# A change to a kernel

A Trainium2 kernel in raw Bass. Each change is traced through the code before it is run; then its result is given, and at the end why.

## The inputs

From the reference program:

~~~python
D_MODEL = 1024
BATCH = 1
SEQ = 256
DEPTH = 2
CHUNK = 64
N_MIXERS = 2
N_SSM_LAYERS = (DEPTH + N_MIXERS - 1) // N_MIXERS
N_ATTN_LAYERS = DEPTH // N_MIXERS
SSM_GROUP = 16
SSM_GROUPS = D_MODEL // SSM_GROUP
SSM_STATE = 64
DT_MIN = 1e-3
DT_MAX = 1e-1
DIFF_HEAD_DIM = 64
DIFF_HEADS = D_MODEL // (2 * DIFF_HEAD_DIM)
V_HEAD_DIM = 2 * DIFF_HEAD_DIM
ROPE_THETA = 10000.0
Q_BLOCK = 128
N_EXPERT_GROUPS = 4
EXPERTS_PER_GROUP = 8
TOP_K = 2
D_EXPERT = D_MODEL // 4
EPS = 1e-6
kernel_name = "hybrid_s5_diffattn_hiermoe_stream"
_drawn_inputs = setup_inputs
def setup_inputs(seed: int = 0) -> dict:
    key = jax.random.key(seed)
    ks = jax.random.split(key, 32)
    f32 = jnp.float32
    def nrm(k, shape, scale):
        return jax.random.normal(k, shape, f32) * scale
    NA, NB, L = N_SSM_LAYERS, N_ATTN_LAYERS, DEPTH
    G, P, HG = SSM_GROUPS, SSM_STATE, SSM_GROUP
    NG, NE, F = N_EXPERT_GROUPS, EXPERTS_PER_GROUP, D_EXPERT
    D = D_MODEL
    n_idx = jnp.arange(P, dtype=f32)
    return {
        'x': nrm(ks[0], (BATCH, SEQ, D), 1.0),
        'norm_mix_g': 1.0 + nrm(ks[1], (L, D), 0.02),
        'norm_ffn_g': 1.0 + nrm(ks[2], (L, D), 0.02),
        'final_norm_g': 1.0 + nrm(ks[3], (D,), 0.02),
        'ssm_w_in': nrm(ks[4], (NA, D, D), D ** -0.5),
        'ssm_lam_re': -0.5 + nrm(ks[5], (NA, G, P), 0.01),
        'ssm_lam_im': math.pi * n_idx + nrm(ks[6], (NA, G, P), 0.01),
        'ssm_log_dt': jax.random.uniform(ks[7], (NA, G), f32, math.log(DT_MIN), math.log(DT_MAX)),
        'ssm_b_re': nrm(ks[8], (NA, G, P, HG), (0.5 / HG) ** 0.5),
        'ssm_b_im': nrm(ks[9], (NA, G, P, HG), (0.5 / HG) ** 0.5),
        'ssm_c_re': nrm(ks[10], (NA, G, HG, P), (0.5 / P) ** 0.5),
        'ssm_c_im': nrm(ks[11], (NA, G, HG, P), (0.5 / P) ** 0.5),
        'ssm_d': nrm(ks[12], (NA, D), 1.0),
        'ssm_w_glu': nrm(ks[13], (NA, D, 2 * D), D ** -0.5),
        'attn_w_qkv': nrm(ks[14], (NB, D, 3 * D), D ** -0.5),
        'attn_lambda_q1': nrm(ks[15], (NB, DIFF_HEAD_DIM), 0.1),
        'attn_lambda_k1': nrm(ks[16], (NB, DIFF_HEAD_DIM), 0.1),
        'attn_lambda_q2': nrm(ks[17], (NB, DIFF_HEAD_DIM), 0.1),
        'attn_lambda_k2': nrm(ks[18], (NB, DIFF_HEAD_DIM), 0.1),
        'attn_subln_g': 1.0 + nrm(ks[19], (NB, V_HEAD_DIM), 0.02),
        'attn_w_o': nrm(ks[20], (NB, D, D), D ** -0.5),
        'moe_w_router_group': nrm(ks[21], (L, D, NG), D ** -0.5),
        'moe_b_router_group': nrm(ks[22], (L, NG), 0.01),
        'moe_w_router_expert': nrm(ks[23], (L, D, NG, NE), D ** -0.5),
        'moe_b_router_expert': nrm(ks[24], (L, NG, NE), 0.01),
        'moe_w_gate': nrm(ks[25], (L, NG, NE, D, F), D ** -0.5),
        'moe_w_up': nrm(ks[26], (L, NG, NE, D, F), D ** -0.5),
        'moe_w_down': nrm(ks[27], (L, NG, NE, F, D), F ** -0.5),
    }
def setup_inputs(seed=0):
    import zlib
    import numpy as np
    out = dict(_drawn_inputs(seed))
    spreads = {}
    factors = {'final_norm_g': 3.013, 'ssm_lam_re': 8.0, 'attn_subln_g': 3.108}
    for name, (base, spread) in spreads.items():
        noise = np.random.default_rng([zlib.crc32(name.encode()), seed]).standard_normal(out[name].shape)
        drawn = base * np.exp(spread * noise) if base else spread * noise
        out[name] = __import__('jax').numpy.asarray(drawn.astype(out[name].dtype))
    for name, factor in factors.items():
        out[name] = (out[name] * factor).astype(out[name].dtype)
    return out
~~~

## The kernel

This version passes the check below. Parts that the changes do not touch are left out, as marked.

~~~python
import math
from contextlib import ExitStack
import numpy as np
import concourse.bass as bass
from concourse import mybir
F32 = mybir.dt.float32
I32 = mybir.dt.int32
BF16 = mybir.dt.bfloat16
ALU = mybir.AluOpType
ACT = mybir.ActivationFunctionType
AX = mybir.AxisListType
P = 128
D = 1024
T = 256
TT = T // P
KD = D // P
EPS = 1e-6
# ... lines 18 to 22 left out
SEG = 8
# ... lines 24 to 27 left out
E = NG * NE
QE = 4
NQ = E // QE
SLOTS = 32
# ... lines 32 to 47 stand in the diff
C_UPTO = C_STEP + NQ * 7
C_TURN = C_UPTO + 9 * 8
# ... lines 50 to 71 stand in the diff
    ang = np.arange(T, dtype=np.float32)[:, None] * inv[None, :]
    cos, sin = np.cos(ang).astype(np.float32), np.sin(ang).astype(np.float32)
    rope = np.concatenate([cos, cos, -sin, sin], axis=1).reshape(TT, P, 128)
    for tt in range(TT):
        c[:, C_ROPE + 128 * tt:C_ROPE + 128 * (tt + 1)] = rope[tt]
    c[:, C_STEP:C_STEP + NQ * 7] = np.tile(SLOTS * np.arange(1, 8), NQ)
# ... lines 78 to 80 left out
def spread(ap, axis, n):
    a = ap.unsqueeze(axis)
    shape = list(a.shape)
    shape[axis] = n
    return a.to_broadcast(shape)
def build(nc, a, out):
    with ExitStack() as ctx:
# ... lines 88 to 90 left out
        def sem(name):
            return ctx.enter_context(nc.semaphore(name))
        ring = sb("ring", [P, UNITS, UNIT])
        x = sb("x", [P, TT, D])
        xr = sb("xr", [P, TT, KD, P])
        hT = sb("hT", [P, KD, T])
        gains = sb("gains", [P, 2, D])
        con = sb("con", [P, C_N])
        wr = sb("wr", [P, 2, KD, NG + E])
        rb = sb("rb", [P, 2, NG + E])
        small = sb("small", [P, 64])
        cum = [sb(f"cum{l}", [P, 17], I32) for l in range(2)]
# ... lines 103 to 110 stand in the diff
        W2 = part(4096, 8192).rearrange("p (i r c) -> p i r c", i=2, r=PAIRS)
        X = part(12288, 64 * M).rearrange("p (i l r h) -> p i l r h", i=2, l=SEG, r=PAIRS)
# ... lines 113 to 153 left out
        GLU_OUT = (4, 6, 0, 2)
# ... lines 155 to 161 stand in the diff
        sel = part(o, 128).bitcast(BF16).rearrange("p (a s) -> p a s", a=TT)
        o += 128
        scw = part(o, 256).rearrange("p (a s) -> p a s", a=TT)
# ... lines 165 to 171 left out
        o += 512
# ... lines 173 to 179 stand in the diff
        o += 72
        slot1 = part(o, 72).rearrange("p (a e) -> p a e", a=TT)
# ... lines 182 to 188 stand in the diff
        items = part(o, 2 * ITEMS + NQ).bitcast(I32)
        o += 2 * ITEMS + NQ
# ... lines 191 to 199 left out
        at = part(9216, 512)
# ... lines 201 to 206 left out
        atT = gains[:, 0, :].rearrange("p (b n) -> p b n", b=2)
        groups = [(0, 0, 4, 4, 6, 7, 0), (0, 4, 4, 4, 6, 7, 0),
# ... lines 209 to 221 stand in the diff
        cleared, half_clear = sem("cleared"), sem("half_clear")
# ... lines 223 to 229 stand in the diff
        state = sem("state")
        y_done, gelu_ready, g_turned, g_ready = (sem(n) for n in ("y_done", "gelu_ready", "g_turned", "g_ready"))
        glu_done, sig_ready, glu_prod = sem("glu_done"), sem("sig_ready"), sem("glu_prod")
        logits_done, gate_sub, gate_exp, mask_ready, pos_done, cum_ready = (
            sem(n) for n in ("logits_done", "gate_sub", "gate_exp", "mask_ready", "pos_done", "cum_ready"))
        sel_ready, scw_ready, gathered, xg_ready = (sem(n) for n in ("sel_ready", "scw_ready", "gathered", "xg_ready"))
        gate_done, gu_done, sil_ready, hid_ready, turned = (
            sem(n) for n in ("gate_done", "gu_done", "sil_ready", "hid_ready", "turned"))
        down_done, y0_ready, y1_ready, scat0, scat1 = (
            sem(n) for n in ("down_done", "y0_ready", "y1_ready", "scat0", "scat1"))
        back_ready, x_new = sem("back_ready"), sem("x_new")
        qkv_done, qkv_kept, v_kept, qk_turned, qkT_ready = (
            sem(n) for n in ("qkv_done", "qkv_kept", "v_kept", "qk_turned", "qkT_ready"))
        lam_sum, lam_exp = sem("lam_sum"), sem("lam_exp")
        scores_done, peak_ready, exp_ready, att_ready, att_turned, attT_ready, av_done = (
            sem(n) for n in ("scores_done", "peak_ready", "exp_ready", "att_ready", "att_turned", "attT_ready", "av_done"))
        osq, ovar, oroot, o_ready, o_turned, oT_ready, wo_done = (
            sem(n) for n in ("osq", "ovar", "oroot", "o_ready", "o_turned", "oT_ready", "wo_done"))
# ... lines 248 to 255 stand in the diff
        def landing(i):
            slot, _, count = plan[i]
# ... lines 258 to 274 left out
        def inputs_kept(copy, o, b):
            src = ps[:, 2 * (o % 2) + b, :].rearrange("p (r i l h) -> p i l r h", r=4, i=2, l=SEG)
            pr = slice(OCT * o + 4 * b, OCT * o + 4 * b + 4)
            for i in range(2):
                copy(X[:, i, 0, pr, 1:SEG], src[:, i, SEG - 1, :, 0:SEG - 1])
                ins = copy(X[:, i, 1:SEG, pr, :], src[:, i, 0:SEG - 1, :, :])
            return ins
# ... lines 282 to 299 stand in the diff
                sp.dma_start(rb[:, l, 0:NG], a["moe_b_router_group"][l].partition_broadcast(P)).then_inc(s_router, 16)
                sp.dma_start(rb[:, l, NG:], a["moe_b_router_expert"][l].rearrange("g e -> (g e)").partition_broadcast(P)).then_inc(s_router, 16)
            def whole(l, q, j):
                i = unit(l, q, j)
                here, _ = landing(i)
                name = ("moe_w_gate", "moe_w_up", "moe_w_down")[j // 2]
# ... lines 306 to 312 stand in the diff
                c0 = 1024 * half + 512 * c
                sp.dma_start(win[u], src[:, :, c0:c0 + 512]).then_inc(landed[u], 16)
            sp.wait_ge(u_done, 4)
            glu(0, 0)
            sp.wait_ge(u_done, 8)
            glu(1, 0)
            sp.wait_ge(v_done, 8)
# ... lines 320 to 326 left out
            sp.wait_ge(g_turned, 4)
            whole(0, 0, 2)
            whole(0, 0, 3)
            sp.wait_ge(glu_done, 3)
            whole(0, 0, 4)
            whole(0, 0, 5)
            sp.wait_ge(glu_done, 4)
            whole(0, 1, 0)
# ... lines 335 to 342 stand in the diff
                    if c < 6:
                        sp.wait_ge(qkv_done, 7 + c)
                    else:
                        sp.wait_ge(wo_done, c - 3)
                    return
                at = last if last < 6 * NQ else last - 6 * NQ - 8
# ... lines 349 to 356 left out
                else:
                    sp.wait_ge(down_done, through[l, q] * 2 + 1)
# ... lines 359 to 361 left out
            for c in range(8):
                freed(unit(0, NQ, c))
                if c < 6:
# ... lines 365 to 370 stand in the diff
                    sp.wait_ge(wo_done, 4)
                whole(1, i // 6, i % 6)
            for tt in range(TT):
                sp.wait_ge(final_ready, tt + 1)
                sp.dma_start(out[0, tt * P:(tt + 1) * P, :], xr[:, tt, :, :].rearrange("p k q -> p (k q)")).then_inc(out_done, 16)
# ... lines 376 to 383 stand in the diff
            def clear(v, pieces):
# ... lines 385 to 387 left out
                ins.then_inc(cleared, 1)
# ... lines 389 to 402 left out
            for o in range(PAIRS // OCT):
# ... lines 404 to 406 left out
                for i in range(2):
# ... lines 408 to 415 left out
                    pool_link(ins, n + 4)
# ... lines 417 to 437 stand in the diff
                act.dma_start(dst, src).then_inc(s, 16)
            dma(lam[:, 0, :], a["ssm_lam_re"][0].rearrange("(r g) p -> r (g p)", g=2), s_lam)
            dma(lam[:, 1, :], a["ssm_lam_im"][0].rearrange("(r g) p -> r (g p)", g=2), s_lam)
            dma(small[0:32, 0:2], a["ssm_log_dt"][0].rearrange("(r g) -> r g", g=2), s_lam)
            dma(drep[0:8, :], a["ssm_d"][0].rearrange("(c p) -> c p", p=P), s_d)
# ... lines 443 to 448 stand in the diff
                    if tt == 0:
                        act.wait_ge(scat1, first)
                    elif i == 2:
                        act.wait_ge(x_new, 1)
                    square(tt, total_S[tt])
                act.wait_ge(var_ready, VARS[i])
# ... lines 455 to 462 stand in the diff
            def root_tile(i, tt):
                act.wait_ge(var_ready, VARS[i] + tt)
# ... lines 465 to 488 stand in the diff
            act.wait_ge(cleared, 2)
            for i in range(2):
                for g in range(2):
                    h = slice(64 * g, 64 * g + 64)
                    act.activation(Cb[h, i, :, 16 * g:16 * g + 16], ps[h, 4 + i, :].rearrange("p (r c) -> p r c", r=PAIRS),
                                   ACT.Copy, scale=(-1.0 if i else 1.0)).then_inc(c_ready, 1)
            act.wait_ge(bbar_ready, 1)
            act.wait_ge(cleared, 6)
# ... lines 497 to 573 left out
            def gates(turn_no):
                act.wait_ge(glu_done, turn_no + 1)
# ... lines 576 to 581 stand in the diff
            root_tile(1, 0)
# ... lines 583 to 585 left out
            act.activation(small[:, 40:41], con[:, C_TURN:C_TURN + 1], ACT.Sqrt)
            square_tile(1, 4)
# ... lines 588 to 602 stand in the diff
                for q in range(NQ):
# ... lines 604 to 632 left out
            def soft(g):
                b, _, heads, sbank, _, _, _ = groups[g]
# ... lines 635 to 698 left out
        def _(dve):
            count = [0]
            def link(ins):
                count[0] += 1
                ins.then_inc(dstep, 1)
                dve.wait_ge(dstep, count[0])
            TTo, TS, STT, RED = dve.tensor_tensor, dve.tensor_scalar, dve.scalar_tensor_tensor, dve.tensor_reduce
            def norm(i):
                dve.wait_ge(squares, 2 * i + 2)
# ... lines 708 to 736 stand in the diff
            TTo(two(L(2)), two(L(0)), dtb, ALU.mult).then_inc(er_ready, 1)
# ... lines 738 to 748 left out
            link(TS(L(6), V(1), PI_IN, -PI_IN, ALU.min, ALU.max))
# ... lines 750 to 766 stand in the diff
            link(TTo(V(2), L(4), L(6), ALU.mult))
            link(TS(V(3), V(1), -1.0, None, ALU.add))
# ... lines 769 to 868 left out
            def carries(half):
                rs = slice(16 * half, 16 * half + 16)
                at = lambda h: X[:, :, 0, rs, h]
# ... lines 872 to 902 left out
            def gated(turn_no):
                n = GLU_ORDER[turn_no]
                tt, c = n % 2, n // 2
# ... lines 906 to 916 stand in the diff
                link(STT(tmp, tmp, -16.0, spread(con[:, C_SLOT:C_SLOT + n], 1, TT), ALU.mult, ALU.add))
                link(RED(least, tmp, AX.X, ALU.min))
                link(TTo(dst, tmp, spread(least, 2, n), ALU.is_equal))
            def moe(l):
# ... lines 921 to 923 left out
                dve.wait_ge(s_router, 128)
# ... lines 925 to 1056 left out
            def rotate(tt, c):
# ... lines 1058 to 1065 left out
                src = ps[:, c if tt == 0 else c % 2, :].rearrange("p (h n) -> p h n", h=8)
# ... lines 1067 to 1072 left out
            def peak(g):
                b, _, heads, sbank, _, _, _ = groups[g]
# ... lines 1075 to 1083 left out
            def combine(g):
                b, _, heads, _, _, _, _ = groups[g]
# ... lines 1086 to 1137 left out
            var_tile(3, 0)
# ... lines 1139 to 1168 stand in the diff
                if tt == TT - 1:
                    ins.then_inc(logits_done, 1)
            for first in (turned, down_done, scat0, scat1):
                pe.sem_inc(first, 1)
            pe.wait_ge(s_con, 16)
            turn(0)
            def inputs(c):
                if c % 4 == 0:
                    pe.wait_ge(landed[c // 4], 16)
# ... lines 1178 to 1187 stand in the diff
            def turn_params():
                pe.wait_ge(lam_ready, 1)
                pe.wait_ge(s_d, 16)
                for n in range(4):
                    pe.transpose(lam_ps[:, n, :], lam2[:, n + 1, :], ident[0:32, 0:32]).then_inc(lam_psum, 1)
                pe.transpose(ps[:, 3, 192:200], drep[0:8, :], ident[0:8, 0:8]).then_inc(lam_psum, 1)
                pe.wait_ge(s_bc, 64)
# ... lines 1195 to 1201 left out
            def turn_w1(o, i):
# ... lines 1203 to 1209 left out
                done = {(0, 1): 2, (1, 0): 4, (1, 1): 6, (2, 0): 8, (3, 0): 10, (3, 1): 14}
# ... lines 1211 to 1265 left out
            def y(o):
# ... lines 1267 to 1275 left out
                for r in range(OCT):
                    for i in range(2):
                        ins = mm(rows(r), Xs[o][:, i, r, :], W2[:, i, OCT * o + r, :], start=False, stop=(i == 1),
                                 skip_group_check=True)
# ... lines 1280 to 1309 left out
            turn_g(3)
# ... lines 1311 to 1323 stand in the diff
                            for i in range(3):
                                ins = mm(ps[:, 4 + k // 4, P * (k % 4):P * (k % 4) + P], parts[i][:, tt, k, :], sel[:, tt, :],
# ... lines 1326 to 1328 left out
                def wait_landed(q, j):
                    for e in range(2):
                        here, count = landing(unit(l, q, j + e))
                        pe.wait_ge(here, count)
                    return [slot_of(unit(l, q, j + e)) for e in range(2)]
                def project_pair(q, j, done):
                    slots = wait_landed(q, j)
# ... lines 1336 to 1342 stand in the diff
                    pe.wait_ge(scw_ready, 2 * n + 2 * l + 2)
                    pe.wait_ge(hid_ready, n + 2)
                    for tt in range(TT):
                        pe.transpose(ps[:, 7, 256 + P * tt:256 + P * tt + P], scw[:, tt, :], ident)
                    for k in range(2):
# ... lines 1348 to 1354 stand in the diff
                    n0, passes = passes_of(pe, l, q)
                    with pe.Fori(0, passes) as p:
# ... lines 1357 to 1364 left out
                        slots = wait_landed(q, 4)
                        pe.wait_ge(back_ready, n + 1)
                        for half in range(2):
                            for k in range(2):
# ... lines 1369 to 1375 stand in the diff
                            pe.wait_ge(y_here, n + 1)
                            for tt in range(TT):
# ... lines 1378 to 1394 stand in the diff
                slot = slot_of(unit(0, NQ, c))
                pe.wait_ge(*landing(unit(0, NQ, c)))
# ... lines 1397 to 1415 left out
            def scores(g):
                b, h0, heads, sbank, _, _, _ = groups[g]
# ... lines 1418 to 1434 left out
            def values(g):
                b, h0, heads, _, _, obank, col = groups[g]
# ... lines 1437 to 1455 left out
            def out_proj(n, bank):
                b, c = n // 2, n % 2
                slot = slot_of(unit(0, NQ, 6 + c))
                pe.wait_ge(*landing(unit(0, NQ, 6 + c)))
                pe.wait_ge(oT_ready, 2 * b + 2)
                if n:
                    pe.wait_ge(mixed, 4 + min(n, 2))
                for k in range(KD):
# ... lines 1464 to 1470 stand in the diff
            project(0, 2)
# ... lines 1472 to 1513 left out
            out_proj(2, 2)
# ... lines 1515 to 1524 stand in the diff
        'attn_lambda_k1', 'attn_lambda_q2', 'attn_lambda_k2', 'attn_subln_g', 'attn_w_o', 'moe_w_router_group',
# ... lines 1526 to 1537 left out
~~~

## The check

Each version is built for the chip and then run in the instruction-level simulator with its race detector on. The run must end, and the outputs must be finite and agree with the reference within bounds. A version can fail by a data race, a semaphore race, a deadlock, NaN or inf, wrong values, a read of memory that it has not written, or a refusal by the build. The simulator fills memory that was never written with NaN and refuses most reads of bytes that still belong to an earlier tile.

## Change 1, to the kernel above

~~~diff
--- before.py
+++ after.py
@@ -32,16 +32,18 @@
 MAXPASS = T // SLOTS
 UNIT = 4096
 UNITS = 6
-SLOTN = 9
+SLOTN = 10
 TURNS = (4, 5, 6, 7, 0, 1, 3, 2)
 LATE = 8
-DENSE = (2, 2, 1, 1, 0, 0, 0, 0, 0)
+SPLIT = 9
+DENSE = (2, 2, 1, 1, 0, 0, 0, 0, 0, 0)
 ITEMS = 32
 NO = -1.0e30
 C_ID = 0
 C_BEFORE = C_ID + P
-C_ONES = C_BEFORE + P
-C_SLOT = C_ONES + P
+C_ONES = C_BEFORE + P // 2
+C_MINUS = C_ONES + P // 2
+C_SLOT = C_MINUS + P // 2
 C_SKIP = C_SLOT + T + SLOTS
 C_ROPE = C_SKIP + PC
 C_STEP = C_ROPE + TT * 4 * 32
@@ -50,22 +52,24 @@
 C_N = C_TURN + 1
 def slot_plan():
     dense = range(6 * NQ, 6 * NQ + 16)
-    order, used, plan = [(s, None) for s in TURNS] + [(LATE, None)], list(DENSE), []
+    order, used, plan = [(s, None) for s in TURNS] + [(LATE, None), (SPLIT, None)], list(DENSE), []
     for i in range(2 * 6 * NQ + 8):
-        at = next(n for n, (s, _) in enumerate(order) if not (s == LATE and i in dense))
+        at = next(n for n, (s, _) in enumerate(order) if not (s == LATE and i in dense) and not (s == SPLIT and i >= 6 * NQ))
         if i == 6 * NQ + 16:
             at = next(n for n, (s, _) in enumerate(order) if s == LATE)
         slot, last = order.pop(at)
         used[slot] += 1
-        plan.append((slot, last, 16 * used[slot]))
+        plan.append((slot, last, (32 if slot == SPLIT else 16) * used[slot]))
         order.append((slot, i))
     return plan
 def constants():
     c = np.zeros((P, C_N), np.float32)
     i = np.arange(P)
     c[:, C_ID:C_ID + P] = np.eye(P)
-    c[:, C_BEFORE:C_BEFORE + P] = i[:, None] < i[None, :]
-    c[:, C_ONES:C_ONES + P] = 1.0
+    ones = np.full((P, P), 0x3F80, np.uint16)
+    c[:, C_BEFORE:C_ONES] = (ones * (i[:, None] < i[None, :])).astype(np.uint16).view(np.float32)
+    c[:, C_ONES:C_MINUS] = ones.view(np.float32)
+    c[:, C_MINUS:C_SLOT] = (np.eye(P) * 0xBF80).astype(np.uint16).view(np.float32)
     c[:, C_SLOT:C_SKIP] = np.arange(1, T + SLOTS + 1)
     c[:, C_SKIP:C_SKIP + PC] = i[:, None] % PC == np.arange(PC)[None, :]
     inv = np.float32(10000.0) ** (-np.arange(0, DH, 2, dtype=np.float32) / np.float32(DH))
@@ -103,8 +107,9 @@
         work = sb("work", [P, 18560])
         ps = ctx.enter_context(nc.psum_tensor("ps", [P, 8, 512], F32))
         ident = con[:, C_ID:C_ID + P]
-        before = con[:, C_BEFORE:C_BEFORE + P]
-        ones = con[:, C_ONES:C_ONES + P]
+        before = con[:, C_BEFORE:C_ONES].bitcast(BF16)
+        ones = con[:, C_ONES:C_MINUS].bitcast(BF16)
+        minus = con[:, C_MINUS:C_SLOT].bitcast(BF16)
         def part(off, n):
             return work[:, off:off + n]
         Fw = part(0, 4096).rearrange("p (r c) -> p r c", r=PAIRS)
@@ -155,7 +160,7 @@
         GLU_ORDER = (0, 2, 1, 3)
         TURN_AT = {1: (4, 6), 3: (0, 6)}
         VARS = (1, 2, 4, 5, 7)
-        TURNED = (1, 2, 4, 5)
+        TURNED = (4, 5, 7, 8)
         o = 0
         xg = part(o, 1024).rearrange("p (k s) -> p k s", k=KD)
         o += 1024
@@ -173,7 +178,10 @@
         lowest = part(o, 1024)
         o += 1024
         parts = [v.bitcast(BF16).rearrange("p (a k q) -> p a k q", a=TT, k=KD)
-                 for v in (hT[:, 0:4, :].rearrange("p k t -> p (k t)"), hT[:, 4:8, :].rearrange("p k t -> p (k t)"), lowest)]
+                 for v in (xr[:, 0, :, :].rearrange("p k q -> p (k q)"), xr[:, 1, :, :].rearrange("p k q -> p (k q)"), lowest)]
+        scales = part(3072, 2 * P).rearrange("p (a n) -> p a n", a=TT)
+        gq = part(18400, 4 * KD).rearrange("p (i k) -> p i k", i=4)
+        BACK = ((4, 3), (6, 7))
         yy = part(o, 1024)
         o += 1024
         lg = part(o, 72).rearrange("p (a n) -> p a n", a=TT)
@@ -182,7 +190,7 @@
         o += 72
         comb = part(o, 72).rearrange("p (a e) -> p a e", a=TT)
         o += 72
-        msk = part(o, 64).rearrange("p (a e) -> p a e", a=TT)
+        msk = part(o, 32).bitcast(BF16).rearrange("p (a e) -> p a e", a=TT)
         o += 64
         rt = part(o, 512)
         o += 512
@@ -209,13 +217,14 @@
                   (1, 0, 2, 0, 4, 6, 0), (1, 2, 2, 2, 4, 6, 256), (1, 4, 2, 0, 4, 7, 0), (1, 6, 2, 2, 4, 7, 256)]
         exps = [8, 16, 20, 24, 28, 32]
         s_d = sem("d_in")
-        s_con, s_x, s_lam, s_bc, s_router, s_gain0, s_gain, s_att = (
-            sem(n) for n in ("con_in", "x_in", "lam_in", "bc_in", "router_in", "gain0_in", "gain_in", "att_in"))
+        s_con, s_x, s_lam, s_bc, s_router, s_gain0, s_gains, s_gain, s_att = (
+            sem(n) for n in ("con_in", "x_in", "lam_in", "bc_in", "router_in", "gain0_in", "gains_in", "gain_in", "att_in"))
         landed = [sem(f"landed{u}") for u in range(SLOTN)]
         out_done = sem("out_done")
         dstep, pstep = sem("dve_steps"), sem("pool_steps")
         squares, var_ready, root_ready, normed = (sem(n) for n in ("squares", "var_ready", "root_ready", "normed"))
-        hT_psum, hT_ready = sem("hT_psum"), sem("hT_ready")
+        hT_psum, hT_ready, hT_late = sem("hT_psum"), sem("hT_ready"), sem("hT_late")
+        h_back, p0_ready, p1_ready, r1_done, r2_done = (sem(n) for n in ("h_back", "p0_ready", "p1_ready", "r1_done", "r2_done"))
         mixed = sem("mixed")
         dt_ready, er_ready, arg_ready, sin_ready = (sem(n) for n in ("dt_ready", "er_ready", "arg_ready", "sin_ready"))
         lam_ready, lam_psum, c_psum, c_ready = (sem(n) for n in ("lam_ready", "lam_psum", "c_psum", "c_ready"))
@@ -223,7 +232,7 @@
         u_done, u4_ready = sem("u_done"), sem("u4_ready")
         w1_ready, w1_first, w2_ready, w1_turned, w1T_ready = (
             sem(n) for n in ("w1_ready", "w1_first", "w2_ready", "w1_turned", "w1T_ready"))
-        part_ready, rest_ready = sem("part_ready"), sem("rest_ready")
+        part_ready = sem("part_ready")
         k_done, k_ready, f_ready, v_done = (sem(n) for n in ("k_done", "k_ready", "f_ready", "v_done"))
         v_kept_x, v_kept_late = sem("v_kept_x"), sem("v_kept_late")
         bbar_ready, block_b, pow_ready = sem("bbar_ready"), sem("block_b"), sem("pow_ready")
@@ -248,8 +257,10 @@
         final_ready = sem("final_ready")
         places = [ring[:, u, :] for u in range(UNITS)] + [part(10208, UNIT), part(10208 + UNIT, UNIT), part(6112, UNIT)]
         win = [v.rearrange("p (k n) -> p k n", k=KD) for v in places]
-        pairs = [v.rearrange("p (e k f) -> p e k f", e=2, k=KD) for v in places]
-        downs = [v.rearrange("p (e k n) -> p e k n", e=2, k=2) for v in places]
+        halves = [(v[:, 0:UNIT // 2], v[:, UNIT // 2:UNIT]) for v in places]
+        halves.append((gains[:].rearrange("p a n -> p (a n)"), hT[:].rearrange("p k t -> p (k t)")))
+        pairs = [[v.rearrange("p (k f) -> p k f", k=KD) for v in both] for both in halves]
+        downs = [[v.rearrange("p (k n) -> p k n", k=2) for v in both] for both in halves]
         plan = slot_plan()
         def slot_of(i):
             return plan[i][0]
@@ -282,18 +293,21 @@
         block = ctx.enter_context(nc.Block())
         @block.sync
         def _(sp):
-            sp.dma_start(x[:], a["x"].rearrange("b (a p) d -> p (b a) d", p=P)).then_inc(s_x, 16)
+            for tt in range(TT):
+                sp.dma_start(x[:, tt, :], a["x"][0, tt * P:(tt + 1) * P, :]).then_inc(s_x, 16)
             sp.dma_start(con[:], a["con"]).then_inc(s_con, 16)
             def columns(i, w, c0, kp):
                 u = i if i < UNITS else slot_of(i)
                 src = w.rearrange("(p k) n -> p k n" if kp else "(k p) n -> p k n", k=KD)
                 sp.dma_start(win[u], src[:, :, c0:c0 + 512]).then_inc(landed[u], 16)
-            sp.dma_start(gains[:, 0, :], a["norm_mix_g"][0].partition_broadcast(P)).then_inc(s_gain0, 16)
+            sp.dma_start(gq[:, 0, :], a["norm_mix_g"][0].rearrange("(q k) -> q k", k=KD)).then_inc(s_gain0, 16)
             columns(0, a["ssm_w_in"][0], 0, True)
             for i, n in enumerate(("re", "im")):
                 sp.dma_start(Bn[:, i, :, :], a["ssm_b_" + n][0].rearrange("(r g) p h -> (g p) r h", g=2)).then_inc(s_bc, 16)
                 sp.dma_start(Cn[:, i, :, :], a["ssm_c_" + n][0].rearrange("(c g) h p -> (g h) c p", g=8)).then_inc(s_bc, 16)
             columns(1, a["ssm_w_in"][0], 512, True)
+            for i, g in ((1, a["norm_ffn_g"][0]), (2, a["norm_mix_g"][1]), (3, a["norm_ffn_g"][1])):
+                sp.dma_start(gq[:, i, :], g.rearrange("(q k) -> q k", k=KD)).then_inc(s_gains, 16)
             for l in range(2):
                 sp.dma_start(wr[:, l, :, 0:NG], a["moe_w_router_group"][l].rearrange("(p k) n -> p k n", k=KD)).then_inc(s_router, 16)
                 sp.dma_start(wr[:, l, :, NG:], a["moe_w_router_expert"][l].rearrange("(p k) g e -> p k (g e)", k=KD)).then_inc(s_router, 16)
@@ -306,7 +320,11 @@
                 w = a[name][l].rearrange("g e r c -> (g e) (r c)")
                 e0 = QE * q + 2 * (j % 2)
                 src = w[e0:e0 + 2, :].rearrange("e (p n) -> p e n", p=P)
-                sp.dma_start(places[slot_of(i)].rearrange("p (e n) -> p e n", e=2), src).then_inc(here, 16)
+                if slot_of(i) == SPLIT:
+                    for e in range(2):
+                        sp.dma_start(halves[SPLIT][e], src[:, e, :]).then_inc(here, 16)
+                else:
+                    sp.dma_start(places[slot_of(i)].rearrange("p (e n) -> p e n", e=2), src).then_inc(here, 16)
             def glu(half, c):
                 u = GLU_AT[half][c]
                 src = a["ssm_w_glu"][0].rearrange("(k p) n -> p k n", k=KD)
@@ -335,8 +353,10 @@
             whole(0, 1, 1)
             through = {}
             def freed(i):
-                last = plan[i][1]
+                slot, last, _ = plan[i]
                 if last is None:
+                    if slot == SPLIT:
+                        sp.wait_ge(h_back, 4)
                     return
                 if 6 * NQ <= last < 6 * NQ + 8:
                     c = last - 6 * NQ
@@ -365,6 +385,8 @@
                     columns(unit(0, NQ, c), a["attn_w_qkv"][0], 512 * c, True)
                 else:
                     columns(unit(0, NQ, c), a["attn_w_o"][0], 512 * (c - 6), False)
+            sp.wait_ge(x_new, 2)
+            sp.dma_start(gains[:, 1, :], a["final_norm_g"].partition_broadcast(P)).then_inc(s_gain, 16)
             for i in range(6 * NQ):
                 freed(unit(1, 0, i))
                 if i == 8:
@@ -376,8 +398,6 @@
             sp.wait_ge(out_done, 32)
         @block.gpsimd
         def _(pool):
-            def gain(i, src):
-                pool.dma_start(gains[:, i % 2, :], src.partition_broadcast(P)).then_inc(s_gain, 16)
             def pool_link(ins, n):
                 ins.then_inc(pstep, 1)
                 pool.wait_ge(pstep, n)
@@ -417,21 +437,6 @@
                     n += 4
                 pool.sem_inc(w2_ready, 1)
             clear(part(0, 4096), 4)
-            pool.wait_ge(y_done, 4)
-            gain(1, a["norm_ffn_g"][0])
-            def split(l):
-                for i in range(2):
-                    pool.wait_ge(part_ready, 3 * l + i + 1)
-                    pool.tensor_tensor(xr[:], xr[:], parts[i], ALU.subtract).then_inc(rest_ready, 1)
-            split(0)
-            for i, g in ((2, a["norm_mix_g"][1]), (3, a["norm_ffn_g"][1]), (4, a["final_norm_g"])):
-                pool.wait_ge(s_gain, 16 * (i - 1))
-                pool.wait_ge(normed, 2 * (i - 1))
-                if i == 4:
-                    pool.wait_ge(mixed, 8)
-                gain(i, g)
-            split(1)
-            pool.wait_ge(s_gain, 64)
         @block.scalar
         def _(act):
             def dma(dst, src, s):
@@ -443,6 +448,14 @@
             def square(tt, src):
                 act.activation(xr[:, tt, :, :].rearrange("p k q -> p (k q)"), src, ACT.Square,
                                accum_out=small[:, 8 + tt:9 + tt]).then_inc(squares, 1)
+            def keep_turned(i, banks):
+                for b in range(2):
+                    if i == 0:
+                        act.wait_ge(hT_psum, b + 1)
+                    for k in (2 * b, 2 * b + 1):
+                        ins = act.activation(hT[:, k, :], ps[:, banks + b, 256 * (k % 2):256 * (k % 2) + 256], ACT.Copy,
+                                             scale=gq[:, i, k:k + 1])
+                    ins.then_inc(hT_ready, 1)
             def norm(i, first):
                 act.activation(small[:, 40:41], con[:, C_TURN:C_TURN + 1], ACT.Sqrt)
                 for tt in range(TT):
@@ -455,8 +468,7 @@
                 act.activation(small[:, 12:14], small[:, 10:12], ACT.Sqrt).then_inc(root_ready, 1)
                 if i < 4:
                     act.wait_ge(hT_psum, TURNED[i])
-                    for b in range(4):
-                        act.copy(hT[:, 2 * b:2 * b + 2, :].rearrange("p k t -> p (k t)"), ps[:, 4 + b, :]).then_inc(hT_ready, 1)
+                    keep_turned(i, 4)
             def square_tile(tt, added):
                 act.wait_ge(mixed, added)
                 square(tt, x[:, tt, :])
@@ -465,24 +477,25 @@
                 act.activation(small[:, 12 + tt:13 + tt], small[:, 10 + tt:11 + tt], ACT.Sqrt).then_inc(root_ready, 1)
             def keep_tile(i, tt):
                 act.wait_ge(hT_psum, TURNED[i] + tt)
-                for b in range(2):
-                    act.copy(hT[:, 4 * b:4 * b + 4, tt * P:(tt + 1) * P],
-                             ps[:, TURN_AT[i][tt] + b, :].rearrange("p (k t) -> p k t", k=4)).then_inc(hT_ready, 1)
+                for k in range(4):
+                    ins = act.activation(hT[:, k, tt * P:(tt + 1) * P], ps[:, TURN_AT[i][tt], P * k:P * k + P], ACT.Copy,
+                                         scale=gq[:, i, k:k + 1])
+                ins.then_inc(hT_ready, 1)
+            act.activation(small[:, 40:41], small[:, 41:42], ACT.Sqrt)
+            act.wait_ge(s_x, 32)
+            for tt in range(TT):
+                square(tt, x[:, tt, :])
+            act.wait_ge(var_ready, 1)
+            act.activation(small[:, 12:14], small[:, 10:12], ACT.Sqrt).then_inc(root_ready, 1)
             act.wait_ge(s_lam, 48)
             act.activation(small[0:32, 2:4], small[0:32, 0:2], ACT.Exp).then_inc(dt_ready, 1)
             act.wait_ge(er_ready, 1)
             act.activation(lam[:, 4, :], lam[:, 2, :], ACT.Exp).then_inc(sin_ready, 1)
-            act.wait_ge(s_x, 16)
-            for tt in range(TT):
-                square(tt, x[:, tt, :])
-            act.wait_ge(var_ready, 1)
-            act.activation(small[:, 12:14], small[:, 10:12], ACT.Sqrt).then_inc(root_ready, 1)
+            act.wait_ge(s_gain0, 16)
+            keep_turned(0, 0)
             act.wait_ge(arg_ready, 1)
             act.activation(lam[:, 5, :], lam[:, 5, :], ACT.Sin).then_inc(sin_ready, 1)
             act.activation(lam[:, 6, :], lam[:, 6, :], ACT.Sin).then_inc(sin_ready, 1)
-            act.wait_ge(hT_psum, 1)
-            for b in range(4):
-                act.copy(hT[:, 2 * b:2 * b + 2, :].rearrange("p k t -> p (k t)"), ps[:, b, :]).then_inc(hT_ready, 1)
             act.wait_ge(c_psum, 1)
             for i in range(2):
                 act.copy(Cc[:, i, :, :].rearrange("p r c -> p (r c)"), ps[:, 4 + i, :]).then_inc(c_ready, 1)
@@ -576,6 +589,7 @@
                 if turn_no >= 1:
                     act.wait_ge(mixed, turn_no)
                 act.activation(sig[:, 0, :], ps[:, GLU_OUT[GLU_ORDER[turn_no]] + 1, :], ACT.Sigmoid).then_inc(sig_ready, 1)
+            act.wait_ge(s_gains, 48)
             gates(0)
             gates(1)
             square_tile(0, 2)
@@ -588,15 +602,23 @@
             root_tile(1, 1)
             keep_tile(1, 1)
             def moe(l):
-                act.wait_ge(logits_done, l + 1)
-                act.copy(parts[0], xr[:]).then_inc(part_ready, 1)
+                act.activation(small[:, 40:41], small[:, 41:42], ACT.Exp)
+                banks = [(tt, b) for tt in range(TT) for b in range(2)]
+                def keep_part(i, done, counter, n):
+                    tt, b = banks[n]
+                    act.wait_ge(done, 4 * l + n + 1)
+                    act.copy(parts[i][:, tt, 4 * b:4 * b + 4, :].rearrange("p k q -> p (k q)"), ps[:, BACK[tt][b], :]).then_inc(counter, 1)
                 act.wait_ge(gate_sub, 2 * l + 1)
                 act.activation(rt[:, 8:16], rt[:, 8:16], ACT.Exp).then_inc(gate_exp, 1)
+                keep_part(0, h_back, p0_ready, 0)
                 act.wait_ge(gate_sub, 2 * l + 2)
                 act.activation(rt[:, 128:144], rt[:, 128:144], ACT.Exp).then_inc(gate_exp, 1)
-                for i in range(2):
-                    act.wait_ge(rest_ready, 2 * l + i + 1)
-                    act.copy(parts[i + 1], xr[:]).then_inc(part_ready, 1)
+                for n in range(1, 4):
+                    keep_part(0, h_back, p0_ready, n)
+                for n in range(4):
+                    keep_part(1, r1_done, p1_ready, n)
+                for n in range(4):
+                    keep_part(2, r2_done, part_ready, n)
                 act.wait_ge(cum_ready, l + 1)
                 act.wait_ge(gathered, 2 * first_item(act, l) + 2)
                 act.copy(xg[:, 4:8, :].rearrange("p k s -> p (k s)"), ps[:, 5, :]).then_inc(xg_ready, 1)
@@ -708,29 +730,46 @@
                 TS(small[:, 10:12], small[:, 8:10], 1.0 / D, EPS, ALU.mult, ALU.add).then_inc(var_ready, 1)
                 dve.wait_ge(root_ready, VARS[i])
                 link(dve.reciprocal(small[:, 14:16], small[:, 12:14]))
-                dve.wait_ge(s_gain, 16 * i)
-                for tt in range(TT):
-                    if i < 4:
-                        STT(xr[:, tt, :, :], x[:, tt, :].rearrange("p (q k) -> p k q", k=KD), small[:, 14 + tt:15 + tt],
-                            gains[:, i % 2, :].rearrange("p (q k) -> p k q", k=KD), ALU.mult, ALU.mult).then_inc(normed, 1)
-                    else:
+                if i == 2:
+                    for tt in range(TT):
+                        scale_tile(tt)
+                    keep_turned(2, 4)
+                else:
+                    dve.wait_ge(s_gain, 16)
+                    for tt in range(TT):
                         STT(xr[:, tt, :, :].rearrange("p k q -> p (k q)"), total_S[tt], small[:, 14 + tt:15 + tt],
-                            gains[:, i % 2, :], ALU.mult, ALU.mult).then_inc(final_ready, 1)
+                            gains[:, 1, :], ALU.mult, ALU.mult).then_inc(final_ready, 1)
+            def scale_tile(tt):
+                TS(scales[:, tt, :], ident, small[:, 14 + tt:15 + tt], None, ALU.mult).then_inc(normed, 1)
+            def keep_turned(i, banks):
+                for b in (2, 3):
+                    dve.wait_ge(hT_psum, TURNED[i] if i else b + 1)
+                    TTo(hT[:, 2 * b:2 * b + 2, :], ps[:, banks + b, :].rearrange("p (k t) -> p k t", k=2),
+                        spread(gq[:, i, 2 * b:2 * b + 2], 2, 256), ALU.mult).then_inc(hT_late, 1)
             def var_tile(i, tt):
                 dve.wait_ge(squares, 2 * i + 1 + tt)
                 TS(small[:, 10 + tt:11 + tt], small[:, 8 + tt:9 + tt], 1.0 / D, EPS, ALU.mult, ALU.add).then_inc(var_ready, 1)
             def norm_tile(i, tt):
                 dve.wait_ge(root_ready, VARS[i] + tt)
                 link(dve.reciprocal(small[:, 14 + tt:15 + tt], small[:, 12 + tt:13 + tt]))
-                dve.wait_ge(s_gain, 16 * i)
-                STT(xr[:, tt, :, :], x[:, tt, :].rearrange("p (q k) -> p k q", k=KD), small[:, 14 + tt:15 + tt],
-                    gains[:, i % 2, :].rearrange("p (q k) -> p k q", k=KD), ALU.mult, ALU.mult).then_inc(normed, 1)
+                scale_tile(tt)
+            def keep_tile(i, tt):
+                dve.wait_ge(hT_psum, TURNED[i] + tt)
+                TTo(hT[:, 4:8, tt * P:(tt + 1) * P], ps[:, TURN_AT[i][tt] + 1, :].rearrange("p (k t) -> p k t", k=4),
+                    spread(gq[:, i, 4:8], 2, P), ALU.mult).then_inc(hT_late, 1)
             dve.sem_inc(hid_ready, 1)
             for k in range(4):
                 ins = dve.memset(part(4096 + 1024 * k, 1024), 0.0)
             ins.then_inc(half_clear, 1)
             L = lambda n: lam[:, n, :]
             V = lambda n: lam2[:, n, :]
+            dve.wait_ge(squares, 2)
+            TS(small[:, 10:12], small[:, 8:10], 1.0 / D, EPS, ALU.mult, ALU.add).then_inc(var_ready, 1)
+            dve.wait_ge(root_ready, 1)
+            link(dve.reciprocal(small[:, 14:16], small[:, 12:14]))
+            dve.wait_ge(s_con, 16)
+            for tt in range(TT):
+                scale_tile(tt)
             dve.wait_ge(dt_ready, 1)
             dtb = spread(small[0:32, 2:4], 2, 64)
             two = lambda v: v.rearrange("p (g c) -> p g c", g=2)
@@ -750,17 +789,11 @@
             link(STT(V(2), L(6), -1.0, L(6), ALU.mult, ALU.max))
             link(TS(L(5), V(2), -1.0, math.pi / 2, ALU.mult, ALU.add))
             dve.sem_inc(arg_ready, 1)
-            dve.wait_ge(squares, 2)
-            TS(small[:, 10:12], small[:, 8:10], 1.0 / D, EPS, ALU.mult, ALU.add).then_inc(var_ready, 1)
             link(TTo(V(0), L(0), L(0), ALU.mult))
             link(TTo(V(1), L(1), L(1), ALU.mult))
             link(TTo(V(0), V(0), V(1), ALU.add))
-            dve.wait_ge(root_ready, 1)
-            link(dve.reciprocal(small[:, 14:16], small[:, 12:14]))
             dve.wait_ge(s_gain0, 16)
-            for tt in range(TT):
-                STT(xr[:, tt, :, :], x[:, tt, :].rearrange("p (q k) -> p k q", k=KD), small[:, 14 + tt:15 + tt],
-                    gains[:, 0, :].rearrange("p (q k) -> p k q", k=KD), ALU.mult, ALU.mult).then_inc(normed, 1)
+            keep_turned(0, 0)
             link(dve.reciprocal(V(0), V(0)))
             dve.wait_ge(sin_ready, 3)
             link(TTo(V(1), L(4), L(5), ALU.mult))
@@ -906,11 +939,15 @@
                 dve.wait_ge(sig_ready, turn_no + 1)
                 link(TTo(sig[:, 1, :], ps[:, GLU_OUT[n], :], sig[:, 0, :], ALU.mult))
                 TTo(x[:, tt, 512 * c:512 * c + 512], x[:, tt, 512 * c:512 * c + 512], sig[:, 1, :], ALU.add).then_inc(mixed, 1)
+            dve.wait_ge(s_gains, 48)
             for tt in range(TT):
                 gated(2 * tt)
+                if tt == 1:
+                    keep_tile(1, 0)
                 gated(2 * tt + 1)
                 var_tile(1, tt)
                 norm_tile(1, tt)
+            keep_tile(1, 1)
             def first_best(dst, v, n, best, tmp, least):
                 link(RED(best, v, AX.X, ALU.max))
                 link(TTo(tmp, v, spread(best, 2, n), ALU.is_equal))
@@ -1139,30 +1176,38 @@
             norm_o(1)
             norm_tile(3, 0)
             add_mix(2, 2)
+            keep_tile(3, 0)
             add_mix(3, 3)
             var_tile(3, 1)
             norm_tile(3, 1)
+            keep_tile(3, 1)
             moe(1)
             norm(4)
         @block.tensor
         def _(pe):
             mm = pe.matmul
+            def by_k(tt):
+                return x[:, tt, :].rearrange("p (q k) -> p k q", k=KD)
             def turn(i):
-                for tt in range(TT):
-                    pe.wait_ge(normed, 2 * i + 1 + tt)
-                    for k in range(KD):
-                        ins = pe.transpose(ps[:, (4 if i else 0) + k // 2, 256 * (k % 2) + P * tt:256 * (k % 2) + P * tt + P],
-                                           xr[:, tt, k, :], ident)
-                ins.then_inc(hT_psum, 1)
+                pe.wait_ge(normed, 2 * i + 2)
+                for b in range(4):
+                    for k in (2 * b, 2 * b + 1):
+                        for tt in range(TT):
+                            ins = mm(ps[:, (4 if i else 0) + b, 256 * (k % 2) + P * tt:256 * (k % 2) + P * tt + P], by_k(tt)[:, k, :],
+                                     scales[:, tt, :], start=True, stop=True)
+                    if i == 0 or b == 3:
+                        ins.then_inc(hT_psum, 1)
             def turn_tile(i, tt):
                 pe.wait_ge(normed, 2 * i + 1 + tt)
                 for k in range(KD):
-                    ins = pe.transpose(ps[:, TURN_AT[i][tt] + k // 4, P * (k % 4):P * (k % 4) + P], xr[:, tt, k, :], ident)
+                    ins = mm(ps[:, TURN_AT[i][tt] + k // 4, P * (k % 4):P * (k % 4) + P], by_k(tt)[:, k, :], scales[:, tt, :],
+                             start=True, stop=True)
                 ins.then_inc(hT_psum, 1)
             def logits(l, tt):
                 if tt == 0:
                     pe.wait_ge(s_router, 128)
-                pe.wait_ge(hT_ready, 8 * l + 6 + 2 * tt)
+                pe.wait_ge(hT_ready, 4 * l + 3 + tt)
+                pe.wait_ge(hT_late, 4 * l + 3 + tt)
                 for k in range(KD):
                     ins = mm(ps[:, 5, 36 * tt:36 * tt + 36], hT[:, k, tt * P:(tt + 1) * P], wr[:, l, k, :],
                              start=(k == 0), stop=(k == KD - 1))
@@ -1178,10 +1223,8 @@
                 if c == 6:
                     pe.wait_ge(bbar_ready, 1)
                 for k in range(KD):
-                    if c == 0 and k == 4:
-                        pe.wait_ge(hT_ready, 4)
-                    if c == 0 and k == 0:
-                        pe.wait_ge(hT_ready, 2)
+                    if c == 0 and k % 2 == 0:
+                        pe.wait_ge(hT_ready if k < 4 else hT_late, k // 2 % 2 + 1)
                     ins = mm(ps[:, c // 2, 256 * (c % 2):256 * (c % 2) + 256], win[c // 4][:, k, P * (c % 4):P * (c % 4) + P],
                              hT[:, k, :], start=(k == 0), stop=(k == KD - 1))
                 ins.then_inc(u_done, 1)
@@ -1311,13 +1354,37 @@
             glu(0, range(4, KD))
             glu(2, range(4, KD))
             glu(1, range(4, KD))
+            def residual(l, tt, half):
+                pe.wait_ge(mixed, 4 * l + 2 + 2 * tt)
+                mm(ps[:, 2 * tt + half, :], ident, x[:, tt, 512 * half:512 * half + 512], start=True, stop=True)
             def moe(l):
+                banks = [(tt, b) for tt in range(TT) for b in range(2)]
+                for tt, b in banks:
+                    for k in range(4):
+                        ins = mm(ps[:, BACK[tt][b], P * k:P * k + P], hT[:, 4 * b + k, tt * P:(tt + 1) * P], ident,
+                                 start=(k == 0), stop=False, skip_group_check=True)
+                    ins.then_inc(h_back, 1)
+                def less(i, ready, done, n):
+                    tt, b = banks[n]
+                    pe.wait_ge(ready, 4 * l + n + 1)
+                    mm(ps[:, BACK[tt][b], :], minus, parts[i][:, tt, 4 * b:4 * b + 4, :].rearrange("p k q -> p (k q)"),
+                       start=False, stop=(i == 1), skip_group_check=True).then_inc(done, 1)
+                for n in range(4):
+                    less(0, p0_ready, r1_done, n)
+                    if n < 3:
+                        residual(l, n // 2, n % 2)
+                less(1, p1_ready, r2_done, 0)
+                less(1, p1_ready, r2_done, 1)
                 pe.wait_ge(mask_ready, l + 1)
                 mm(ps[:, 5, 128:160], before, msk[:, 0, :], start=True, stop=True)
                 mm(ps[:, 5, 160:192], before, msk[:, 1, :], start=True, stop=False)
                 mm(ps[:, 5, 160:192], ones, msk[:, 0, :], start=False, stop=True)
                 mm(ps[:, 5, 192:224], ones, msk[:, 0, :], start=True, stop=False)
                 mm(ps[:, 5, 192:224], ones, msk[:, 1, :], start=False, stop=True).then_inc(pos_done, 1)
+                less(1, p1_ready, r2_done, 2)
+                less(1, p1_ready, r2_done, 3)
+                pe.wait_ge(part_ready, 4 * l + 2)
+                residual(l, 1, 1)
                 def gather(ks):
                     for k in ks:
                         for tt in range(TT):
@@ -1336,7 +1403,7 @@
                     for k in range(KD):
                         for e in range(QE):
                             s = slice(32 * e, 32 * e + 32)
-                            ins = mm(ps[s, 6 + j // 2, 0:256], xg[:, k, s], pairs[slots[e // 2]][:, e % 2, k, :],
+                            ins = mm(ps[s, 6 + j // 2, 0:256], xg[:, k, s], pairs[slots[e // 2]][e % 2][:, k, :],
                                      start=(k == 0), stop=(k == KD - 1))
                     ins.then_inc(done, 1)
                 def turn_hid(n):
@@ -1348,7 +1415,7 @@
                         ins = pe.transpose(ps[:, 7, P * k:P * k + P], hid[:, P * k:P * k + P], ident)
                     ins.then_inc(turned, 1)
                 pe.wait_ge(cum_ready, l + 1)
-                pe.wait_ge(part_ready, 3 * l + 3)
+                pe.wait_ge(part_ready, 4 * l + 4)
                 pe.wait_ge(sel_ready, 2 * (first_item(pe, l) + l) + 2)
                 gather(range(KD))
                 for q in range(NQ):
@@ -1369,7 +1436,7 @@
                                 for e in range(QE):
                                     s = slice(32 * e, 32 * e + 32)
                                     ins = mm(ps[s, 6 + half, :], hidT[:, P * k + 32 * e:P * k + 32 * e + 32],
-                                             downs[slots[e // 2]][:, e % 2, k, 512 * half:512 * half + 512],
+                                             downs[slots[e // 2]][e % 2][:, k, 512 * half:512 * half + 512],
                                              start=(k == 0), stop=(k == 1))
                             ins.then_inc(down_done, 1)
                         for half, (y_here, scat) in enumerate(((y0_ready, scat0), (y1_ready, scat1))):
@@ -1378,17 +1445,11 @@
                                 ins = mm(ps[:, 2 * tt + half, :], swT[:, P * tt:P * tt + P],
                                          yy[:, 512 * half:512 * half + 512], start=False, stop=True, skip_group_check=True)
                             ins.then_inc(scat, 1)
-            def residual(l, tt):
-                pe.wait_ge(mixed, 4 * l + 2 + 2 * tt)
-                for half in range(2):
-                    mm(ps[:, 2 * tt + half, :], ident, x[:, tt, 512 * half:512 * half + 512], start=True, stop=True)
             turn_tile(1, 0)
-            residual(0, 0)
             glu(3, range(KD))
             logits(0, 0)
             turn_tile(1, 1)
             logits(0, 1)
-            residual(0, 1)
             moe(0)
             turn(2)
             def project(tt, c):
@@ -1464,7 +1525,8 @@
                     ins = mm(ps[:, bank, :], oT[:, k, b * P:(b + 1) * P], win[slot][:, k, :],
                              start=(k == 0), stop=(k == KD - 1))
                 ins.then_inc(wo_done, 1)
-            pe.wait_ge(hT_ready, 12)
+            pe.wait_ge(hT_ready, 6)
+            pe.wait_ge(hT_late, 6)
             project(0, 0)
             project(0, 1)
             turn_qk(0, 0)
@@ -1515,10 +1577,8 @@
             turn_tile(3, 0)
             out_proj(3, 3)
             logits(1, 0)
-            residual(1, 0)
             turn_tile(3, 1)
             logits(1, 1)
-            residual(1, 1)
             moe(1)
 _INS = ['x', 'norm_mix_g', 'norm_ffn_g', 'final_norm_g', 'ssm_w_in', 'ssm_lam_re', 'ssm_lam_im', 'ssm_log_dt',
         'ssm_b_re', 'ssm_b_im', 'ssm_c_re', 'ssm_c_im', 'ssm_d', 'ssm_w_glu', 'attn_w_qkv', 'attn_lambda_q1',
~~~

### Trace

1. The diff in order.
   - Constants: `SLOTN` becomes 10, `SPLIT = 9` is added, and the ones and triangle tables become packed bf16. A bf16 minus-identity is new.
   - `slot_plan`: slot 9 serves units below 48, counting 32 per use.
   - Views: `parts[0]` and `parts[1]` move to `xr`. New views are `scales` at 3072, `gq` at 18400 and `BACK` banks 4, 3, 6, 7. `msk` becomes bf16.
   - Semaphores: `s_gains`, `hT_late`, `h_back`, `p0_ready`, `p1_ready`, `r1_done`, `r2_done`. `halves` gains the pair (gains, hT).
   - Sync: x arrives in two DMAs, gains go to `gq`, split loads are added, and the final gain is a late DMA.
   - Pool: gain loads and `split` go.
   - ACT: `keep_turned`, an early `Sqrt`, three rounds of `keep_part`, an `Exp` at the head of `moe`.
   - DVE: `scale_tile` and half of the hT evacuation.
   - PE: norm by diagonal matmul, residual subtraction in PSUM, and `residual` moved into `moe`.

2. Packed constants. `ones` is 128x128 uint16, whose float32 view has 64 columns. `C_ONES - C_BEFORE` is 64, and so are the next two spans. 0x3F80 is bf16 1.0 and 0xBF80 is -1.0. `.bitcast(BF16)` restores 128 columns, so these agree. `msk` holds 32 words, or 64 bf16, for [2, 32]; both operands of the position matmuls are bf16.

3. Slot plan, with NQ = 8. Units 0 to 7 take `TURNS`, 8 takes LATE, 9 takes SPLIT; the ten then rotate, so SPLIT gets 9, 19, 29, 39 with counts 32, 64, 96, 128. Units 48 to 63 skip both extra slots and 64 takes LATE. Each SPLIT load issues two DMAs of +16, matching 32. `pairs[slots[e // 2]][e % 2]` selects a 2048-word half, and hT is 8 x 256 = 2048.

4. Can the first SPLIT load overwrite hT too soon? `freed` waits `h_back, 4`. In `moe(0)` that count comes after the last matmul reading hT, with logits earlier on PE. The last SPLIT use, unit 39, ends before `x_new, 2`, which holds the final gain DMA. `atT` is gains row 0 and that DMA writes row 1, so the bytes are disjoint.

5. Turn counters. `hT_psum` reaches 4 from `turn(0)`, 5 and 6 from tiles of norm 1, 7 from `turn(2)`, then 8 and 9. `TURNED = (4, 5, 7, 8)` plus tt gives 5, 6, 7, 8, 9. `hT_ready` and `hT_late` each go 2, 3, 4, 6, 7, 8. Logits wait on 3, 4 and 7, 8; `project` waits on 6. In `inputs(0)`, k = 0, 2, 4, 6 give ready 1, ready 2, late 1, late 2. `normed` goes 2, 3, 4, 6, 7, 8, as PE expects.

6. Bank sharing in `turn(0)`. PE finishes bank b before incrementing `hT_psum` to b + 1, and each reader waits for that. `inputs(0)` writes bank 0 only after `hT_ready` 1, when ACT has finished bank 0. The DVE multiply takes one PSUM tensor and one SBUF tensor, which its ports allow.

7. The residual chain. `start=(k == 0)` clears the bank's written-bits; k = 1 to 3 then overwrite at disjoint columns. The Trainium skill's PSUM page says that a matmul without the first flag adds where the bit is set, so `minus` times part 0 subtracts correctly. For n = 0, ACT waits `h_back` 1, PE waits `p0_ready` 1, ACT waits `r1_done` 1, PE waits `p1_ready` 1, ACT waits `r2_done` 1. For n = 3 of layer 1 every one of these is 8.

8. Can PE and ACT block each other there? PE waits `mask_ready` after `less(1, ..)` for n = 0, 1. Both gate `Exp`s precede ACT's `keep_part(1, ..)`, so DVE has them. ACT's third round at n = 2 waits for PE past the mask, which needs no third-round result. No cycle appears.

9. Bank 3 is both `BACK[0][1]` and the target of `residual(l, 1, 1)`. `pe.wait_ge(part_ready, 4 * l + 2)` covers n = 1, which is bank 3. Gather into banks 4 and 5 waits `part_ready, 4 * l + 4`. Both uses are separated.

10. `scales` at words 3072 to 3327 lies inside `Fw` (0 to 4095). In set-up DVE passes `hT_psum` 4, after PE's last read, before it continues the parameter work. Which other buffers use 3072, and which use words 18400 to 18431, is decided partly in lines left out. Slots 6 and 7 end at 10208 + 8192 = 18400, so `gq` clears them.

11. The new first ACT compute instruction is `act.activation(small[:, 40:41], small[:, 41:42], ACT.Sqrt)`. Who writes column 41? `small = sb("small", [P, 64])` is only an allocation. Printed writers are the DMA into `small[0:32, 0:2]`, `small[0:32, 2:4]`, columns 8 to 15, and column 40. None reaches 41.

12. Might a left-out line write it? Before this instruction ACT only starts DMAs and defines functions, and none of the printed DMAs targets column 41. There is no semaphore wait before the `Sqrt`. A write by DVE or Pool inside the block would not be ordered before it. DVE's printed opening clears `part(4096 + ..)`, not `small`. Only an unseen initialisation ahead of the block could help.

13. The sibling warm-up reads `con[:, C_TURN:C_TURN + 1]`, a column loaded by DMA. The new one runs before any `s_con` wait and takes a cell with no printed writer. `moe` repeats the read with `ACT.Exp`. The result in column 40 has no printed reader, so output values would not suffer; the operand read itself is of unwritten bytes filled with NaN.

14. Weighing. The counters, slots and bank reuse close. The one access without a closing line is the read of `small[:, 41:42]`, met first on ACT on every schedule. The forecast is a read of never-written memory. It is less than certain, since the value is dead and a left-out line might initialise it.

Verdict before the run: it reads memory that it has not written, or goes out of bounds (chance of passing: 32 in 100).

### Result

The version read memory that it had not written, or went out of bounds.

~~~text
RuntimeError: Attempt to read data for sbuf tensor small (id: 14) accessed memory that's uninitialized
~~~

## Trying a fix

Steps 11 to 13 found this fault. The message's tensor `small` (id: 14) is the [P, 64] allocation, and its uninitialized bytes are column 41, which the early `Sqrt` reads. A repair that keeps this operand must write that column and order the write before the read. The `Exp` in `moe` makes the same slip and can read the loaded `con` column.

~~~diff
--- before.py
+++ after.py
@@ -225,4 +225,5 @@
         squares, var_ready, root_ready, normed = (sem(n) for n in ("squares", "var_ready", "root_ready", "normed"))
         hT_psum, hT_ready, hT_late = sem("hT_psum"), sem("hT_ready"), sem("hT_late")
+        warm_ready = sem("warm_ready")
         h_back, p0_ready, p1_ready, r1_done, r2_done = (sem(n) for n in ("h_back", "p0_ready", "p1_ready", "r1_done", "r2_done"))
         mixed = sem("mixed")
@@ -482,4 +483,5 @@
                                          scale=gq[:, i, k:k + 1])
                 ins.then_inc(hT_ready, 1)
+            act.wait_ge(warm_ready, 1)
             act.activation(small[:, 40:41], small[:, 41:42], ACT.Sqrt)
             act.wait_ge(s_x, 32)
@@ -603,5 +605,5 @@
             keep_tile(1, 1)
             def moe(l):
-                act.activation(small[:, 40:41], small[:, 41:42], ACT.Exp)
+                act.activation(small[:, 40:41], con[:, C_TURN:C_TURN + 1], ACT.Exp)
                 banks = [(tt, b) for tt in range(TT) for b in range(2)]
                 def keep_part(i, done, counter, n):
@@ -758,4 +760,5 @@
                 TTo(hT[:, 4:8, tt * P:(tt + 1) * P], ps[:, TURN_AT[i][tt] + 1, :].rearrange("p (k t) -> p k t", k=4),
                     spread(gq[:, i, 4:8], 2, P), ALU.mult).then_inc(hT_late, 1)
+            dve.memset(small[:, 41:42], 0.0).then_inc(warm_ready, 1)
             dve.sem_inc(hid_ready, 1)
             for k in range(4):
~~~

DVE writes column 41 before any of its waits, and ACT waits for that write's own increment, so the `Sqrt` reads zeros and no wait cycle can form. The `Exp` follows printed ACT reads of the same `con` column. One semaphore is added and no SBUF space. The remaining risk is a second fault hidden by this early stop, likely in the reuse of the work area by `scales` or `gq`, which rests partly on left-out lines. Chance of passing: 66 in 100.

The patched version passed the check.

The run confirms that the read of column 41 is cured: DVE writes the cell and ACT waits for that write. It does not show that the `Exp` hunk was needed, since the same wait covers a later ACT read of that column. The early `Sqrt` stays in place but gives up its start without a wait on DVE. The patched version was not run on a chip.

## Why change 1 failed

The rule comes from the check: memory that was never written is NaN, and reading it as this activation does fails even when the result is dead. Before the change the printed warm-ups read `con[:, C_TURN:C_TURN + 1]`, a column of the DMA-loaded constants. On a chip, stale bytes in the new operand would change no printed value, as far as the printed lines show (not run on a chip).

The trace in hindsight. The forecast was right. Step 11 decided it by asking who writes column 41, and step 12 by finding no wait ahead of the read; both hold. Step 12 left open an initialisation in left-out lines, and the result settles that there was none in time. Step 10 left open who else uses words 3072 to 3327 and `gq`. The patch leaves their use as it was, and the patched version passed, so the check found nothing there. No second fault showed.

To carry over. When an instruction is added, moved or given another operand, find the write that fills each operand and what orders that write before the read, even if the result is never used.
